# Pool-queue ordering around the expert-row gathers, and clearing the tail of the expert output buffer

A Trainium2 kernel in raw Bass, reviewed for correctness before it was run.

## The reference

~~~python
import math
import jax
import jax.numpy as jnp
from jax import lax
import numpy as np
D_MODEL = 1024
BATCH = 1
SEQ = 512
DEPTH = 2
GRID_W = 64
CTX_LEN = 256
HG_HEADS = 4
HG_DK = 128
HG_DV = 128
HG_WIDTH = HG_HEADS * HG_DK
HG_VWIDTH = HG_HEADS * HG_DV
F_MIN = 1e-30
RET_HEADS = 4
RET_DK = 128
RET_DV = 256
RET_QK = RET_HEADS * RET_DK
RET_V = RET_HEADS * RET_DV
ROPE_BASE = 10000.0
CHUNK = 64
N_GROUPS = 4
EXPERTS_PER_GROUP = 8
N_EXPERTS = N_GROUPS * EXPERTS_PER_GROUP
TOP_K = 2
D_EXPERT = 256
MOE_BLOCK = 128
N_MOD = 6
EPS = 1e-6
IN_SIZES = (HG_WIDTH, HG_WIDTH, HG_WIDTH, HG_VWIDTH, HG_VWIDTH, RET_QK, RET_QK, RET_V, RET_V, D_MODEL, D_MODEL)
D_IN = sum(IN_SIZES)
IN_SPLITS = tuple(int(s) for s in np.cumsum(IN_SIZES)[:-1])
kernel_name = 'hybrid_hgrn2_retention_hmoe_block'
def rms_norm(a, w):
    a32 = a.astype(jnp.float32)
    out = a32 * lax.rsqrt(jnp.mean(a32 * a32, axis=-1, keepdims=True) + EPS) * w.astype(jnp.float32)
    return out.astype(a.dtype)
def modulate(h, shift, scale):
    return h * (1 + scale) + shift
def heads(a, n_heads):
    b, l, w = a.shape
    return a.reshape(b, l, n_heads, w // n_heads).transpose(0, 2, 1, 3)
def merge_heads(o):
    b, h, l, dh = o.shape
    return o.transpose(0, 2, 1, 3).reshape(b, l, h * dh)
def rope_1d(x, pos):
    d = x.shape[-1]
    inv = ROPE_BASE ** (-jnp.arange(0, d, 2, dtype=jnp.float32) / d)
    ang = pos.astype(jnp.float32)[:, None] * inv
    cos, sin = jnp.cos(ang), jnp.sin(ang)
    x1, x2 = jnp.split(x.astype(jnp.float32), 2, axis=-1)
    return jnp.concatenate([x1 * cos - x2 * sin, x1 * sin + x2 * cos], axis=-1).astype(x.dtype)
def rope_2d(x, row_pos, col_pos):
    xr, xc = jnp.split(x, 2, axis=-1)
    return jnp.concatenate([rope_1d(xr, row_pos), rope_1d(xc, col_pos)], axis=-1)
def chunk_recurrence(q, k, v, log_f, s0):
    b_, h_, t_, _ = q.shape
    dv = v.shape[-1]
    dg = log_f.shape[-1]
    n = t_ // CHUNK
    def blocks(a):
        return jnp.moveaxis(a.astype(jnp.float32).reshape(b_, h_, n, CHUNK, a.shape[-1]), 2, 0)
    mask = jnp.tril(jnp.ones((CHUNK, CHUNK), dtype=bool))[:, :, None]
    def step(s, xs):
        qc, kc, vc, gc = xs
        b = jnp.cumsum(gc, axis=2)
        b_last = b[:, :, -1:, :]
        o_inter = jnp.einsum('bhtd,bhde->bhte', qc * jnp.exp(b), s)
        diff = b[:, :, :, None, :] - b[:, :, None, :, :]
        rel = jnp.where(mask, jnp.exp(jnp.minimum(diff, 0.0)), 0.0)
        if dg == 1:
            scores = jnp.einsum('bhtd,bhsd->bhts', qc, kc) * rel[..., 0]
        else:
            scores = jnp.einsum('bhtd,bhsd,bhtsd->bhts', qc, kc, rel)
        o = o_inter + jnp.einsum('bhts,bhse->bhte', scores, vc)
        s_new = s * jnp.exp(b_last[:, :, 0, :])[..., None] + jnp.einsum('bhsd,bhse->bhde', kc * jnp.exp(b_last - b), vc)
        return s_new, o
    s_fin, o = lax.scan(step, s0, (blocks(q), blocks(k), blocks(v), blocks(log_f)))
    return jnp.moveaxis(o, 0, 2).reshape(b_, h_, t_, dv), s_fin
def flip_seq(a):
    return jnp.flip(a, axis=2)
def two_way(ctx_in, lat_in):
    qc, kfc, kbc, vc, gfc, gbc = ctx_in
    ql, kfl, kbl, vl, gfl, gbl = lat_in
    b_, h_, _, dk = qc.shape
    s0 = jnp.zeros((b_, h_, dk, vc.shape[-1]), jnp.float32)
    oc_f, sc_f = chunk_recurrence(qc, kfc, vc, gfc, s0)
    oc_b, sc_b = chunk_recurrence(flip_seq(qc), flip_seq(kbc), flip_seq(vc), flip_seq(gbc), s0)
    ol_f, _ = chunk_recurrence(ql, kfl, vl, gfl, sc_f)
    ol_b, _ = chunk_recurrence(flip_seq(ql), flip_seq(kbl), flip_seq(vl), flip_seq(gbl), sc_b)
    return oc_f + flip_seq(oc_b), ol_f + flip_seq(ol_b)
def hgrn_lower_bounds(logits):
    p = jax.nn.softmax(logits.astype(jnp.float32), axis=0)
    return jnp.clip(jnp.cumsum(p, axis=0) - p[0], 0.0, 1.0 - 1e-6)
def hgrn_forget(z, lb):
    z = z.astype(jnp.float32)
    sig = jax.nn.sigmoid(z)
    f = lb + (1 - lb) * sig
    log_f = jnp.log(jnp.maximum(f, F_MIN))
    k = (1 - lb) * (1 - sig)
    return heads(k, HG_HEADS), heads(log_f, HG_HEADS)
def token_mixer(h, lc, row_pos, col_pos, w_in, lb_f, lb_b, hg_norm_w, ret_logit, ret_gn_w, w_o_hg, w_o_ret, w_out):
    b_, l_, _ = h.shape
    t_ = l_ - lc
    proj = h @ w_in
    hq, hf_f, hf_b, hi, hg, rq, rk, rv, rg, ga, gb = jnp.split(proj, IN_SPLITS, axis=-1)
    q_hg = heads(jax.nn.silu(hq), HG_HEADS) * (HG_DK ** -0.5)
    i_hg = heads(hi, HG_HEADS)
    k_f, lf_f = hgrn_forget(hf_f, lb_f)
    k_b, lf_b = hgrn_forget(hf_b, lb_b)
    parts = (q_hg, k_f, k_b, i_hg, lf_f, lf_b)
    o_hg_c, o_hg_l = two_way([p[:, :, :lc] for p in parts], [p[:, :, lc:] for p in parts])
    o_hg = jnp.concatenate([o_hg_c, o_hg_l], axis=2)
    o_hg = o_hg * lax.rsqrt(jnp.mean(o_hg * o_hg, axis=-1, keepdims=True) + EPS)
    o_hg = merge_heads(o_hg) * hg_norm_w.astype(jnp.float32) * jax.nn.silu(hg.astype(jnp.float32))
    y_hg = o_hg.astype(h.dtype) @ w_o_hg
    q_r = heads(rq, RET_HEADS) * (RET_DK ** -0.5)
    k_r = heads(rk, RET_HEADS)
    v_r = heads(rv, RET_HEADS)
    q_c, q_l = q_r[:, :, :lc], rope_2d(q_r[:, :, lc:], row_pos, col_pos)
    k_c, k_l = k_r[:, :, :lc], rope_2d(k_r[:, :, lc:], row_pos, col_pos)
    log_gamma = jax.nn.log_sigmoid(ret_logit.astype(jnp.float32))
    def decay(direction, length):
        return jnp.broadcast_to(log_gamma[direction][None, :, None, None], (b_, RET_HEADS, length, 1))
    o_r_c, o_r_l = two_way([q_c, k_c, k_c, v_r[:, :, :lc], decay(0, lc), decay(1, lc)],
                           [q_l, k_l, k_l, v_r[:, :, lc:], decay(0, t_), decay(1, t_)])
    o_r = jnp.concatenate([o_r_c, o_r_l], axis=2)
    mu = jnp.mean(o_r, axis=-1, keepdims=True)
    var = jnp.mean(jnp.square(o_r - mu), axis=-1, keepdims=True)
    o_r = merge_heads((o_r - mu) * lax.rsqrt(var + EPS)) * ret_gn_w.astype(jnp.float32)
    o_r = o_r * jax.nn.silu(rg.astype(jnp.float32))
    y_ret = o_r.astype(h.dtype) @ w_o_ret
    y = (jax.nn.sigmoid(ga) * y_hg + jax.nn.sigmoid(gb) * y_ret) @ w_out
    return y[:, :lc], y[:, lc:]
def hierarchical_moe(h, wg, bg, we, be, w_gate, w_up, w_down):
    n_tok, d = h.shape
    h32 = h.astype(jnp.float32)
    g_logits = h32 @ wg.astype(jnp.float32) + bg.astype(jnp.float32)
    g_prob = jax.nn.softmax(g_logits, axis=-1)
    grp = jnp.argmax(g_logits, axis=-1)
    g_val = jnp.take_along_axis(g_prob, grp[:, None], axis=1)
    e_logits = (h32 @ we.astype(jnp.float32) + be.astype(jnp.float32)).reshape(n_tok, N_GROUPS, EXPERTS_PER_GROUP)
    e_in_grp = jnp.take_along_axis(e_logits, grp[:, None, None], axis=1)[:, 0]
    top_val, top_idx = lax.top_k(e_in_grp, TOP_K)
    weights = g_val * jax.nn.softmax(top_val, axis=-1)
    expert = grp[:, None] * EXPERTS_PER_GROUP + top_idx
    n_assign = n_tok * TOP_K
    flat_e = expert.reshape(-1)
    flat_tok = jnp.repeat(jnp.arange(n_tok), TOP_K)
    flat_w = weights.reshape(-1)
    order = jnp.argsort(flat_e)
    e_sorted = flat_e[order]
    tok_sorted = flat_tok[order]
    counts = jnp.bincount(flat_e, length=N_EXPERTS)
    padded = ((counts + MOE_BLOCK - 1) // MOE_BLOCK) * MOE_BLOCK
    seg_start = jnp.cumsum(counts) - counts
    pad_end = jnp.cumsum(padded)
    pad_start = pad_end - padded
    dest = pad_start[e_sorted] + (jnp.arange(n_assign) - seg_start[e_sorted])
    n_blocks = (n_assign + N_EXPERTS * (MOE_BLOCK - 1) + MOE_BLOCK - 1) // MOE_BLOCK
    buf_tok = jnp.full((n_blocks * MOE_BLOCK,), n_tok, jnp.int32).at[dest].set(tok_sorted.astype(jnp.int32))
    block_expert = jnp.minimum(jnp.searchsorted(pad_end, jnp.arange(n_blocks) * MOE_BLOCK, side='right'), N_EXPERTS - 1)
    h_pad = jnp.concatenate([h, jnp.zeros((1, d), h.dtype)], axis=0)
    x_blocks = h_pad[buf_tok].reshape(n_blocks, MOE_BLOCK, d)
    def expert_block(args):
        xb, e = args
        return (jax.nn.silu(xb @ w_gate[e]) * (xb @ w_up[e])) @ w_down[e]
    y_buf = lax.map(expert_block, (x_blocks, block_expert)).reshape(n_blocks * MOE_BLOCK, d)
    y_assign = y_buf[dest] * flat_w[order][:, None].astype(h.dtype)
    return jax.ops.segment_sum(y_assign, tok_sorted, num_segments=n_tok)
def setup_inputs(seed: int = 0) -> dict:
    key = jax.random.key(seed)
    ks = jax.random.split(key, 26)
    f32 = jnp.float32
    d = D_MODEL
    def nrm(k, shape, scale):
        return jax.random.normal(k, shape, f32) * scale
    base_decay_logit = jnp.asarray(np.log(2.0 ** (5 + np.arange(RET_HEADS)) - 1.0), f32)
    return {
        'x': nrm(ks[0], (BATCH, SEQ, d), 1.0),
        'c': nrm(ks[1], (BATCH, d), 1.0),
        'ctx': nrm(ks[2], (BATCH, CTX_LEN, d), 1.0),
        'c_ctx': nrm(ks[3], (d,), 1.0),
        'w_mod': nrm(ks[4], (DEPTH, d, N_MOD * d), 0.5 * d ** -0.5),
        'b_mod': nrm(ks[5], (DEPTH, N_MOD * d), 0.02),
        'norm_mix_w': 1.0 + nrm(ks[6], (DEPTH, d), 0.05),
        'norm_ffn_w': 1.0 + nrm(ks[7], (DEPTH, d), 0.05),
        'w_in': nrm(ks[8], (DEPTH, d, D_IN), d ** -0.5),
        'hgrn_lb_logits': nrm(ks[9], (2, DEPTH, HG_WIDTH), 1.0),
        'hgrn_norm_w': 1.0 + nrm(ks[10], (DEPTH, HG_VWIDTH), 0.05),
        'ret_decay_logit': base_decay_logit + nrm(ks[11], (DEPTH, 2, RET_HEADS), 0.1),
        'ret_gn_w': 1.0 + nrm(ks[12], (DEPTH, RET_V), 0.05),
        'w_o_hgrn': nrm(ks[13], (DEPTH, HG_VWIDTH, d), HG_VWIDTH ** -0.5),
        'w_o_ret': nrm(ks[14], (DEPTH, RET_V, d), RET_V ** -0.5),
        'w_out': nrm(ks[15], (DEPTH, d, d), d ** -0.5),
        'router_group_w': nrm(ks[16], (DEPTH, d, N_GROUPS), d ** -0.5),
        'router_group_b': nrm(ks[17], (DEPTH, N_GROUPS), 0.01),
        'router_expert_w': nrm(ks[18], (DEPTH, d, N_EXPERTS), d ** -0.5),
        'router_expert_b': nrm(ks[19], (DEPTH, N_EXPERTS), 0.01),
        'expert_w_gate': nrm(ks[20], (DEPTH, N_EXPERTS, d, D_EXPERT), d ** -0.5),
        'expert_w_up': nrm(ks[21], (DEPTH, N_EXPERTS, d, D_EXPERT), d ** -0.5),
        'expert_w_down': nrm(ks[22], (DEPTH, N_EXPERTS, D_EXPERT, d), D_EXPERT ** -0.5),
        'final_norm_w': 1.0 + nrm(ks[23], (d,), 0.05),
    }
def reference(x, c, ctx, c_ctx, w_mod, b_mod, norm_mix_w, norm_ffn_w, w_in, hgrn_lb_logits, hgrn_norm_w,
              ret_decay_logit, ret_gn_w, w_o_hgrn, w_o_ret, w_out, router_group_w, router_group_b,
              router_expert_w, router_expert_b, expert_w_gate, expert_w_up, expert_w_down, final_norm_w):
    b_, t_, d = x.shape
    lc = ctx.shape[1]
    ROWS = t_ // GRID_W
    row_pos = jnp.repeat(jnp.arange(ROWS), GRID_W)
    col_pos = jnp.tile(jnp.arange(GRID_W), ROWS)
    lb_fwd = hgrn_lower_bounds(hgrn_lb_logits[0])
    lb_bwd = hgrn_lower_bounds(hgrn_lb_logits[1])
    silu_c = jax.nn.silu(c)
    silu_cc = jax.nn.silu(c_ctx)
    for layer in range(DEPTH):
        mod_x = (silu_c @ w_mod[layer] + b_mod[layer])[:, None, :]
        mod_c = (silu_cc @ w_mod[layer] + b_mod[layer])[None, None, :]
        sh1x, sc1x, g1x, sh2x, sc2x, g2x = jnp.split(mod_x, N_MOD, axis=-1)
        sh1c, sc1c, g1c, sh2c, sc2c, g2c = jnp.split(mod_c, N_MOD, axis=-1)
        h = jnp.concatenate([modulate(rms_norm(ctx, norm_mix_w[layer]), sh1c, sc1c),
                             modulate(rms_norm(x, norm_mix_w[layer]), sh1x, sc1x)], axis=1)
        y_c, y_x = token_mixer(h, lc, row_pos, col_pos, w_in[layer], lb_fwd[layer], lb_bwd[layer],
                               hgrn_norm_w[layer], ret_decay_logit[layer], ret_gn_w[layer],
                               w_o_hgrn[layer], w_o_ret[layer], w_out[layer])
        x = x + g1x * y_x
        moe_args = (router_group_w[layer], router_group_b[layer], router_expert_w[layer], router_expert_b[layer],
                    expert_w_gate[layer], expert_w_up[layer], expert_w_down[layer])
        h_x = modulate(rms_norm(x, norm_ffn_w[layer]), sh2x, sc2x)
        if layer < DEPTH - 1:
            ctx = ctx + g1c * y_c
            h_c = modulate(rms_norm(ctx, norm_ffn_w[layer]), sh2c, sc2c)
            tokens = jnp.concatenate([h_c, h_x], axis=1).reshape(-1, d)
            y = hierarchical_moe(tokens, *moe_args).reshape(b_, lc + t_, d)
            ctx = ctx + g2c * y[:, :lc]
            x = x + g2x * y[:, lc:]
        else:
            y = hierarchical_moe(h_x.reshape(-1, d), *moe_args).reshape(b_, t_, d)
            x = x + g2x * y
    return rms_norm(x, final_norm_w)
_drawn_inputs = setup_inputs
def setup_inputs(seed=0):
    import zlib
    import numpy as np
    out = dict(_drawn_inputs(seed))
    spreads = {}
    factors = {'hgrn_lb_logits': 6.256,
     'hgrn_norm_w': 4.887,
     'ret_gn_w': 4.771,
     'router_group_b': 45.223,
     'router_expert_b': 22.775,
     'norm_ffn_w': 2.721}
    for name, (base, spread) in spreads.items():
        noise = np.random.default_rng([zlib.crc32(name.encode()), seed]).standard_normal(out[name].shape)
        drawn = base * np.exp(spread * noise) if base else spread * noise
        out[name] = jnp.asarray(drawn.astype(out[name].dtype))
    for name, factor in factors.items():
        out[name] = (out[name] * factor).astype(out[name].dtype)
    return out
~~~

## The kernel before

This version passed the check below.

Parts that the change does not touch are left out, as marked.

~~~python
from contextlib import ExitStack
import concourse.bass as bass
from concourse import mybir
F32 = mybir.dt.float32
BF16 = mybir.dt.bfloat16
I32 = mybir.dt.int32
U32 = mybir.dt.uint32
ALU = mybir.AluOpType
ACT = mybir.ActivationFunctionType
AX = mybir.AxisListType
P = 128
D = 1024
KD = D // P
LAT, CTX = 512, 256
TOK = CTX + LAT
TT = TOK // P
DEPTH = 2
SEG = ((0, CTX, 1), (CTX, TOK, 0))
HEADS = 4
DV = 256
C = 64
LEVELS = 6
PART = 256
NPART = TOK // PART
UNITS = HEADS * 2 * NPART
EPS = 1e-6
F_MIN = 1e-30
QSCALE = float(P) ** -0.5
NG, NPG = 4, 8
NE = NG * NPG
DE = 256
BLK = 128
TOPK = 2
NBMAX = NE + TOPK * TOK // BLK
NBMAX += NBMAX % 2
CAP = NBMAX * BLK
XW = TOK + P
GROUPS = [("ff", 512, 0), ("fb", 1024, 0), ("q", 0, 0), ("v", 1536, 1), ("g", 2048, 0),
          ("rq", 2560, 0), ("rk", 3072, 0), ("rv0", 3584, 1), ("rv1", 4096, 1), ("rg0", 4608, 0), ("rg1", 5120, 0),
          ("ga0", 5632, 0), ("ga1", 6144, 0), ("gb0", 6656, 0), ("gb1", 7168, 0)]
NHG = 5
TILES = [(g, m) for g, (_, _, tm) in enumerate(GROUPS) for m in range(TT // 2 if tm else 4)]
TILES_HG = sum(1 for g, _ in TILES if g < NHG)
STEPS = len(TILES) - TILES_HG
SCR = {"rq": 0, "rk": 4, "rg0": 8, "rg1": 12, "ga0": 16, "ga1": 20, "gb0": 24, "gb1": 28}
UNIT_AT = {u * STEPS // UNITS: u for u in range(UNITS)}
NMOD = 6 * D // 512
USES = NMOD + len(GROUPS) + 4
V_BMOD, V_MIX, V_FFN, V_HGN, V_GN, V_FIN, V_RB, V_LB, V_N = 0, 48, 56, 64, 68, 76, 84, 85, 101
PER_LAYER = {}
# ... lines 51 to 67 left out
def build(nc, a):
    with ExitStack() as ctx:
        def sb(name, shape, dt=F32):
            return ctx.enter_context(nc.sbuf_tensor(name, shape, dt))
        sems = {}
        def sem(name):
            if name not in sems:
                sems[name] = ctx.enter_context(nc.semaphore(name))
            return sems[name]
        def after(name, L, n):
            return sem(name), L * PER_LAYER.get(name, 0) + n
        xT = sb("xT", [P, KD, TOK])
        hT = sb("hT", [P, KD, TOK])
        ring = sb("ring", [P, 2, KD, 512])
        cst = sb("cst", [P, 2 * P + 2 * 7 * C])
        ident, meanw = cst[:, 0:P], cst[:, P:2 * P]
        masks = [cst[:, 2 * P + i * 7 * C:2 * P + (i + 1) * 7 * C].rearrange("p (l t) -> p l t", l=7) for i in range(2)]
        eps = sb("eps", [P, 1])
        ccrow = sb("ccrow", [16, P])
        cT = sb("cT", [P, 16])
        vrow = sb("vrow", [V_N, P])
        vec = sb("vec", [P, V_N])
        modT = sb("modT", [P, 48, 2])
        amod = sb("amod", [P, 2, KD, 2])
        lbm = sb("lbm", [P, 4, 8])
        dec = sb("dec", [P, 6, 8])
        wrt = sb("wrt", [P, KD, NG + NE])
        AR = 29000
        arena = sb("arena", [P, AR])
        def ar(off, n, **kw):
            assert off + n <= AR
# ... lines 99 to 103 left out
        hq = ar(0, 3072, a=4)
        sig = [ar(3072, 3072, a=4), ar(6144, 3072, a=4)]
        hv = ar(9216, 3072, a=TT)
        hgate = ar(12288, 3072, a=4)
        E = ar(15360, 8 * PART, a=8)
        QL = ar(17408, 7 * PART, a=7)
        KL = ar(19200, 7 * PART, a=7)
        Pc = ar(20992, 4 * (C + 1), a=4)
        ff = ar(21252, PART)
        kk = ar(21508, PART)
        gg = ar(21764, 4 * (C + 1), a=4)
        keep = ar(22024, 4 * (C + 1), a=4)
        msk = ar(22284, 7 * C, a=7)
        scT = ar(22732, C)
        kTs = ar(22796, P)
        S = ar(22924, 3 * P, a=3)
        oacc = ar(23308, TT * P, a=TT)
        stage = [ar(24076, 1024), ar(25100, 1024)]
        junk = ar(26124, P)
        ss = ar(26252, 16)
        rgate = ar(15360, 6144, a=8)
        rqk = [ar(0, 1536, a=2), ar(1536, 1536, a=2)]
        rv = [ar(3072, 1536, a=TT), ar(4608, 1536, a=TT)]
        rtmp = ar(6144, LAT)
        PT = ar(6656, 3584)
        Wd = ar(10240, XW)
        Dc = ar(11136, XW)
        rc = ar(21504, 2 * LAT + P + 3 * XW)
        cosT, sinT, perm = rc[:, 0:512], rc[:, 512:1024], rc[:, 1024:1152]
        XX, XP, XN = [rc[:, 1152 + i * XW:1152 + (i + 1) * XW] for i in range(3)]
        on = ar(25344, 512, a=2)
        wtmp = ar(25856, XW)
        dtmp = ar(26752, XW)
        rst = ar(27648, 64)
        merged = ar(0, 6144, a=8)
        gab = [ar(6144, 1536, a=2), ar(7680, 1536, a=2)]
        ytmp = ar(9216, TOK)
        WE = [ar(i * 6144, 6144) for i in range(2)]
        XB = [ar(12288 + i * 1024, 1024) for i in range(2)]
        XT = [ar(14336 + i * 1024, 1024, a=8) for i in range(2)]
        sg = [ar(16384 + i * 256, 256) for i in range(2)]
        hid = [ar(16896 + i * 256, 256) for i in range(2)]
        hidT = [ar(17408 + i * 256, 256, a=2) for i in range(2)]
        YB = [ar(17920 + i * 1024, 1024) for i in range(2)]
        mc = ar(20000, P + NBMAX * NE + NE + NBMAX)
        tri, jm = mc[:, 0:P], mc[:, P:P + NBMAX * NE].rearrange("p (j e) -> p j e", e=NE)
        io = mc[:, P + NBMAX * NE:P + NBMAX * NE + NE]
        lgT = ar(21700, TOK)
        Lg = ar(22470, TT * 36, a=TT)
        ro = ar(22700, 2300)
        hstg = [ar(25000, 1024), ar(26024, 1024)]
        trib = sb("trib", [P, 2 * P], BF16)
        Mb = sb("Mb", [P, TT, NE], BF16)
        u8 = sb("u8", [P, 2 * TT, 8], U32)
        slots = sb("slots", [P, 4, TT], U32)
        tokid = sb("tokid", [P, TT], I32)
        idx0 = sb("idx0", [P, NBMAX], I32)
        idxs = sb("idxs", [P, NBMAX], I32)
        idxc = sb("idxc", [P, 2], I32)
        ebi = sb("ebi", [1, NBMAX + 2], I32)
        ps = ctx.enter_context(nc.psum_tensor("ps", [P, 8, 512], F32))
        def pair(b):
            return ps[:, b:b + 2, :].rearrange("p b n -> p (b n)")
        def tokens(b):
            return pair(b)[:, 256:1024]
        def dram(name, shape, dt=F32):
            return nc.dram_tensor(name, shape, dt, kind="Internal").ap()
        scr = dram("scr", (32, P, TOK))
        scrv = dram("scrv", (TOK, 1024))
        hrow = dram("hrow", (TOK, D))
        yrow = dram("yrow", (CAP, D))
        idxd = [dram(f"idxd{i}", (CAP, 1), I32) for i in range(DEPTH)]
        def uses(L):
            out = [a["w_mod"][L][:, g * 512:(g + 1) * 512] for g in range(NMOD)]
            out += [a["w_in"][L][:, c:c + 512] for _, c, _ in GROUPS]
            out += [a[n][L][:, c:c + 512] for n in ("w_o_ret", "w_out") for c in (0, 512)]
            return [x.rearrange("(k p) n -> p k n", p=P) for x in out]
        def used(L, n):
            if n < NMOD:
                return after("mod_mm", L, n + 1)
            n -= NMOD
            if n < len(GROUPS):
                return after("proj_mm", L, 1 + max(i for i, (g, _) in enumerate(TILES) if g == n))
            n -= len(GROUPS)
            return after("y_mm", L, 4 * (n + 1)) if n < 2 else after("out_mm", L, 4 * (n - 1))
        stream = [(L, n, x) for L in range(DEPTH) for n, x in enumerate(uses(L))]
        def ring_ready(eng, L, n):
            i = L * USES + n
            eng.wait_ge(sem(f"ring{i % 2}"), 16 * (i // 2 + 1))
        def reg_wait(eng, s, v, least=1):
            eng.wait_ge(s, v)
            if not isinstance(v, int):
                eng.wait_ge(s, least)
        def ret_transposes(pe, L, i):
            pe.wait_ge(*after("ro_ev", L, i + 1))
            if i >= 2:
                pe.wait_ge(*after("rg_done", L, i - 1))
            for e in range(2):
                mm = pe.transpose(ps[:, 6 + i % 2, e * P:(e + 1) * P], on[:, i % 2, e * P:(e + 1) * P], ident)
            mm.then_inc(sem("roT_mm"), 1)
        def head_gate(dve, L, h):
            dve.wait_ge(*after("oT_mm", L, h + 1))
            dve.scalar_tensor_tensor(out=hgate[:, h, :], in0=pair(6)[:, 0:TOK], scalar=vec[:, V_HGN + h:V_HGN + h + 1],
# ... lines 207 to 217 left out
        def _(sp):
# ... lines 219 to 231 left out
            for L in range(DEPTH):
# ... lines 233 to 250 left out
                for k, (g, m) in enumerate(TILES):
                    i = k - TILES_HG
                    if i >= 0:
                        sp.wait_ge(*after("proj_ev", L, k + 1))
                        name, _, tm = GROUPS[g]
                        if tm:
                            c0 = 512 if name == "rv1" else 0
                            dst = scrv[2 * m * P:(2 * m + 2) * P, c0:c0 + 512].rearrange("(b p) n -> p b n", p=P)
                            src = stage[i % 2].rearrange("p (b n) -> p b n", b=2)
                        else:
                            dst, src = scr[SCR[name] + m], stage[i % 2][:, 0:TOK]
                        sp.dma_start(dst, src).then_inc(sem(f"spill{i % 2}"), 16)
                    if k + 1 == len(TILES) or TILES[k + 1][0] != g:
# ... lines 264 to 298 left out
                sp.wait_ge(*after("plan", L, 1))
                npairs = sp.value_load(ebi[0:1, NBMAX:NBMAX + 1], min_val=NE // 2, max_val=NBMAX // 2)
                last = sp.value_load(ebi[0:1, NBMAX + 1:NBMAX + 2], min_val=NE - 2, max_val=NBMAX - 2)
                def weights(i, b, which):
                    e = sp.value_load(ebi[0:1, bass.ds(2 * i + b, 1)], min_val=0, max_val=NE - 1)
# ... lines 304 to 314 left out
                def stores(i, b, j):
                    reg_wait(sp, sem(f"yev_a{L}"), 2 * i + b + 1)
                    reg_wait(sp, sem(f"yev_v{L}"), 2 * i + b + 1)
                    dst = yrow[bass.ds(j * BLK, BLK), :]
                    sp.dma_start(dst, YB[b]).then_inc(sem(f"yst{b}_{L}"), 16)
                for b in range(2):
                    weights(0, b, 0)
                    weights(0, b, 1)
                with sp.Fori(1, npairs) as i:
                    for b in range(2):
                        weights(i, b, 0)
# ... lines 326 to 328 left out
                for b in range(2):
                    sp.wait_ge(sem(f"yev_a{L}"), last + b + 1)
                    sp.wait_ge(sem(f"yev_v{L}"), last + b + 1)
                    sp.dma_start(yrow[bass.ds((last + b) * BLK, BLK), :], YB[b]).then_inc(sem(f"yst{b}_{L}"), 16)
            for t in range(LAT // P):
                sp.wait_ge(sem("o_ev"), t + 1)
# ... lines 335 to 338 left out
        def _(pe):
# ... lines 340 to 359 left out
            for L in range(DEPTH):
# ... lines 361 to 534 left out
                pe.wait_ge(*after("hstg", L, TT))
                npairs = pe.value_load(ebi[0:1, NBMAX:NBMAX + 1], min_val=NE // 2, max_val=NBMAX // 2)
                def blocks(i):
                    first = isinstance(i, int)
                    for b in range(2):
                        j = 2 * i + b
                        reg_wait(pe, sem(f"xg{b}_{L}"), 16 * i + 16, 16)
                        if not first or b:
                            reg_wait(pe, sem(f"xt_a{L}"), j)
                            reg_wait(pe, sem(f"xt_v{L}"), j)
                        for k in range(KD):
                            mm = pe.transpose(pair(0)[:, k * P:(k + 1) * P], XB[b][:, k:D:KD], ident)
                        mm.then_inc(sem(f"xt_mm{L}"), 1)
                    for b in range(2):
                        j = 2 * i + b
                        reg_wait(pe, sem(f"wgu{b}_{L}"), 32 * i + 32, 32)
                        reg_wait(pe, sem(f"xt_a{L}"), j + 1)
                        reg_wait(pe, sem(f"xt_v{L}"), j + 1)
                        for k in range(KD):
                            mm = pe.matmul(ps[:, 2 + b, :], XT[b][:, k, :], WE[b][:, k * 512:(k + 1) * 512], start=k == 0,
                                           stop=k == KD - 1)
                        mm.then_inc(sem(f"g_mm{L}"), 1)
                    for b in range(2):
                        j = 2 * i + b
                        reg_wait(pe, sem(f"hid{L}"), j + 1)
                        for k in range(2):
                            mm = pe.transpose(ps[:, 4, k * P:(k + 1) * P], hid[b][:, k:DE:2], ident)
                        mm.then_inc(sem(f"ht_mm{L}"), 1)
                        reg_wait(pe, sem(f"hidT{L}"), j + 1)
                        reg_wait(pe, sem(f"wd{b}_{L}"), 16 * i + 16, 16)
                        if not first or b:
                            reg_wait(pe, sem(f"yev_a{L}"), j)
                            reg_wait(pe, sem(f"yev_v{L}"), j)
                        for n in range(2):
                            for k in range(2):
# ... lines 570 to 573 left out
                blocks(0)
                with pe.Fori(1, npairs) as i:
                    blocks(i)
                for t in range(TT):
# ... lines 578 to 594 left out
        def _(act):
# ... lines 596 to 602 left out
                    act.activation(hT[:, m, :], xT[:, m, :], ACT.Square).then_inc(sem(f"sq{tag}"), 1)
            def norm_rstd(tag, L):
                act.wait_ge(*after(f"ms{tag}", L, 1))
                link(act.activation(rstd, tokens(0), ACT.Ln, bias=eps[:]))
                act.activation(rstd, rstd, ACT.Exp, scale=-0.5).then_inc(sem(f"rstd{tag}"), 1)
            def norm_shift(tag, L, shift, T=SEG):
                n = 0
                for m in range(KD):
                    for s0, s1, s in T:
                        n += 1
                        act.wait_ge(*after(f"hm{tag}", L, n))
                        act.activation(hT[:, m, s0:s1], hT[:, m, s0:s1], ACT.Identity,
                                       bias=modT[:, shift * 8 + m, s:s + 1]).then_inc(sem(f"h{tag}"), 1)
            act.wait_ge(sem("init"), 1)
            act.wait_ge(sem("cc_mm"), 1)
            act.activation(cT[:], ps[:, 7, 0:16], ACT.Silu).then_inc(sem("cT"), 1)
            act.wait_ge(sem("cT"), 1)
            act.activation(eps[:], eps[:], ACT.Copy).then_inc(sem("cT"), 1)
            for L in range(DEPTH):
                for g in range(NMOD):
                    act.wait_ge(*after("mod_mm", L, g + 1))
                    act.activation(mrow[0:2, g * 512:(g + 1) * 512], ps[0:2, 4 + g % 2, :], ACT.Copy).then_inc(sem("mod_ev"), 1)
                act.wait_ge(*after("pre", L, 3))
                act.activation(lbm[:, 0, :], lbm[:, 0, :], ACT.Exp).then_inc(sem("pre_a"), 1)
                act.activation(lbm[:, 1, :], lbm[:, 1, :], ACT.Exp).then_inc(sem("pre_a"), 1)
                link(act.activation(dec[:, 1, :], dec[:, 1, :], ACT.Exp, scale=-1.0))
                act.activation(dec[:, 1, :], dec[:, 1, :], ACT.Ln, bias=1.0).then_inc(sem("pre_a"), 1)
                act.wait_ge(sem("x_cp"), KD)
                if L:
                    act.wait_ge(*after("x_end", L - 1, KD * TT))
                norm_squares("_mix", L)
                norm_rstd("_mix", L)
                act.wait_ge(*after("amod", L, 1))
                norm_shift("_mix", L, 0)
                def unit_log(u):
                    act.wait_ge(*after("f", L, u + 1))
                    act.activation(gg[:, :, 1:C + 1], ff.rearrange("p (c t) -> p c t", t=C), ACT.Ln).then_inc(sem("lnf"), 1)
                def unit_exp(u):
                    act.wait_ge(*after("dd", L, u + 1))
                    act.activation(E, E, ACT.Exp).then_inc(sem("ee"), 1)
                def head_norm(h):
                    act.wait_ge(*after("o_evh", L, 12 * (h + 1)))
                    for t in range(TT):
                        link(act.activation(junk, oacc[:, t, :], ACT.Square, accum_out=ss[:, t:t + 1]))
                    link(act.activation(ss[:, 8:8 + TT], ss[:, 0:TT], ACT.Ln, scale=1.0 / P, bias=eps[:]))
                    act.activation(ss[:, 8:8 + TT], ss[:, 8:8 + TT], ACT.Exp, scale=-0.5).then_inc(sem("hr"), 1)
                for k, (g, m) in enumerate(TILES):
                    name, _, tm = GROUPS[g]
                    b = 2 * (k % 2)
                    st = k - TILES_HG
                    if st == 0:
                        unit_log(0)
                        unit_exp(0)
                    act.wait_ge(*after("proj_mm", L, k + 1))
                    src = tokens(b)
                    if name in ("ff", "fb"):
                        ins = act.activation(sig[name == "fb"][:, m, :], src, ACT.Sigmoid)
                    elif name == "q":
                        ins = act.activation(hq[:, m, :], src, ACT.Silu)
                    elif name == "g":
                        ins = act.activation(hgate[:, m, :], src, ACT.Silu)
                    elif name == "v":
                        ins = act.activation(hv[:, 2 * m:2 * m + 2, :], ps[:, b:b + 2, :], ACT.Copy)
                    else:
                        if st >= 2:
                            act.wait_ge(*after(f"spill{st % 2}", L, 16 * (st // 2)))
                        fn = {"rg": ACT.Silu, "ga": ACT.Sigmoid, "gb": ACT.Sigmoid}.get(name[:2], ACT.Copy)
                        if tm:
                            ins = act.activation(stage[st % 2], pair(b), fn)
                        else:
                            ins = act.activation(stage[st % 2][:, 0:TOK], src, fn, scale=QSCALE if name == "rq" else 1.0)
                    ins.then_inc(sem("proj_ev"), 1)
                    if st in UNIT_AT:
                        u = UNIT_AT[st]
                        if u + 1 < UNITS:
                            unit_log(u + 1)
                            unit_exp(u + 1)
                        if u % 6 == 5:
                            head_norm(u // 6)
                act.wait_ge(*after("rc_ld", L, 32))
                act.wait_ge(*after("hgate", L, HEADS))
                for h in range(HEADS):
                    lf, lb = dec[:, 3, h:h + 1], dec[:, 3, 4 + h:5 + h]
                    if h:
                        act.wait_ge(*after("rsc_ev", L, 8 * h))
                    act.activation(Wd, XP, ACT.Exp, scale=lf).then_inc(sem("dt"), 1)
                    act.activation(wtmp, XN, ACT.Exp, scale=lb).then_inc(sem("dt"), 1)
                    act.activation(Dc, XX, ACT.Exp, scale=lf, bias=dec[:, 4, h:h + 1]).then_inc(sem("dt"), 1)
                    act.activation(dtmp, XX, ACT.Exp, scale=dec[:, 5, 4 + h:5 + h], bias=dec[:, 4, 4 + h:5 + h]).then_inc(sem("dt"), 1)
                    for t in range(TT):
                        i = TT * h + t
                        act.wait_ge(*after("rvar", L, i + 1))
                        r = rst[:, 32 + 4 * (i % 2):33 + 4 * (i % 2)]
                        link(act.activation(r, rst[:, 17 + 4 * (i % 2):18 + 4 * (i % 2)], ACT.Ln, bias=eps[:]))
                        act.activation(r, r, ACT.Exp, scale=-0.5).then_inc(sem("rr"), 1)
                act.wait_ge(*after("x_mid", L, 2 * KD))
                norm_squares("_ffn", L)
                norm_rstd("_ffn", L)
                norm_shift("_ffn", L, 3)
                act.wait_ge(*after("lg_mm", L, 1))
                act.activation(lgT[0:36, :], tokens(2)[0:36, :], ACT.Identity, bias=vec[0:36, V_RB:V_RB + 1]).then_inc(sem("lgT"), 1)
                for t in range(TT):
                    act.wait_ge(*after("hrow_mm", L, t + 1))
# ... lines 706 to 711 left out
                act.wait_ge(*after("plan", L, 1))
                npairs = act.value_load(ebi[0:1, NBMAX:NBMAX + 1], min_val=NE // 2, max_val=NBMAX // 2)
                def blocks(i):
                    first = isinstance(i, int)
                    for b in range(2):
                        j = 2 * i + b
                        if not first:
                            reg_wait(act, sem(f"g_mm{L}"), j - 1)
                        reg_wait(act, sem(f"xt_mm{L}"), j + 1)
                        act.activation(XT[b][:, 0:4, :], ps[:, 0, :].rearrange("p (k t) -> p k t", k=4), ACT.Copy).then_inc(sem(f"xt_a{L}"), 1)
                    for b in range(2):
                        j = 2 * i + b
                        if not first:
                            reg_wait(act, sem(f"hid{L}"), j - 1)
                        reg_wait(act, sem(f"g_mm{L}"), j + 1)
                        act.activation(sg[b], ps[:, 2 + b, 0:DE], ACT.Silu).then_inc(sem(f"sg{L}"), 1)
                    for b in range(2):
                        j = 2 * i + b
                        if not first:
                            reg_wait(act, sem(f"yst{b}_{L}"), 16 * i, 16)
                        reg_wait(act, sem(f"d_mm{L}"), j + 1)
                        act.activation(YB[b][:, 0:512], ps[:, 5, :], ACT.Copy).then_inc(sem(f"yev_a{L}"), 1)
                blocks(0)
                with act.Fori(1, npairs) as i:
                    blocks(i)
            act.wait_ge(*after("x_end", DEPTH - 1, KD * TT))
# ... lines 738 to 745 left out
        def _(dve):
# ... lines 747 to 764 left out
            for L in range(DEPTH):
# ... lines 766 to 971 left out
                sl = r_(1410, 4 * TT, a=4)
                ebf = r_(1440, NBMAX + 2)
                link(dve.memset(pad, -3.0e38))
                link(dve.tensor_copy(pad[:, :, 0:NG], Lg[:, :, 0:NG]))
# ... lines 976 to 1019 left out
                for n in range(1, TT):
                    link(dve.tensor_scalar(bs, cnt, float(n * BLK), None, ALU.is_gt))
                    link(dve.tensor_tensor(nb, nb, bs, ALU.add))
                link(dve.tensor_tensor_scan(inc, one32, nb, 0.0, ALU.mult, ALU.add))
                link(dve.tensor_tensor(bs, inc, nb, ALU.subtract))
                for c0 in range(0, NBMAX, NBMAX // 2):
                    n2 = NBMAX // 2
                    jt = r_(1500, n2 * NE, a=n2)
                    link(dve.tensor_tensor(jt, jm[:, c0:c0 + n2, :], inc.unsqueeze(1).to_broadcast([P, n2, NE]), ALU.is_ge))
                    link(dve.tensor_reduce(ebf[:, c0:c0 + n2], jt, AX.X, ALU.add))
                link(dve.tensor_scalar(ebf[:, 0:NBMAX], ebf[:, 0:NBMAX], float(NE - 1), None, ALU.min))
                hb = mc[:, P + NBMAX * NE + NE:P + NBMAX * NE + NE + NBMAX]
                link(dve.tensor_tensor(hb, hb, inc[:, NE - 1:NE].to_broadcast([P, NBMAX]), ALU.is_lt))
                link(dve.tensor_reduce(ebf[:, NBMAX:NBMAX + 1], hb[:, 0:NBMAX:2], AX.X, ALU.add))
                link(dve.tensor_scalar(ebf[:, NBMAX + 1:NBMAX + 2], ebf[:, NBMAX:NBMAX + 1], 2.0, -2.0, ALU.mult, ALU.add))
                dve.tensor_copy(ebi[0:1, :], ebf[0:1, :]).then_inc(sem("plan"), 1)
                for i, O in enumerate((O1, O2)):
                    for dst, tab in ((rk, rank), (bb, bs.unsqueeze(1).to_broadcast([P, TT, NE]))):
                        t4 = tmp4.rearrange("p (a b) -> p a b", a=TT)
                        link(dve.tensor_tensor(t4, O, tab, ALU.mult))
                        link(dve.tensor_reduce(dst[:, i, :], t4, AX.X, ALU.add))
                link(dve.tensor_scalar(rj, rk, float(BLK), None, ALU.is_ge))
                for n in range(2, TT):
                    link(dve.tensor_scalar(t6, rk, float(n * BLK), None, ALU.is_ge))
                    link(dve.tensor_tensor(rj, rj, t6, ALU.add))
                link(dve.tensor_tensor(bb, bb, rj, ALU.add))
                link(dve.tensor_scalar(rj, rj, float(-BLK), None, ALU.mult))
                link(dve.tensor_tensor(rk, rk, rj, ALU.add))
                link(dve.tensor_scalar(t6, bb, float(BLK), None, ALU.mult))
                link(dve.tensor_tensor(sl[:, 0:2, :], t6, rk, ALU.add))
                link(dve.tensor_scalar(t6, rk, float(NBMAX), None, ALU.mult))
                link(dve.tensor_tensor(sl[:, 2:4, :], t6, bb, ALU.add))
                dve.tensor_copy(slots[:], sl).then_inc(sem("slots"), 1)
                npairs = dve.value_load(ebi[0:1, NBMAX:NBMAX + 1], min_val=NE // 2, max_val=NBMAX // 2)
                def blocks(i):
                    first = isinstance(i, int)
                    for b in range(2):
                        j = 2 * i + b
                        if not first:
                            reg_wait(dve, sem(f"g_mm{L}"), j - 1)
                        reg_wait(dve, sem(f"xt_mm{L}"), j + 1)
                        dve.tensor_copy(XT[b][:, 4:8, :], ps[:, 1, :].rearrange("p (k t) -> p k t", k=4)).then_inc(sem(f"xt_v{L}"), 1)
                    for b in range(2):
                        j = 2 * i + b
                        reg_wait(dve, sem(f"sg{L}"), j + 1)
                        if not first:
                            reg_wait(dve, sem(f"ht_mm{L}"), j - 1)
                        dve.tensor_tensor(hid[b], ps[:, 2 + b, DE:2 * DE], sg[b], ALU.mult).then_inc(sem(f"hid{L}"), 1)
                    for b in range(2):
                        j = 2 * i + b
                        reg_wait(dve, sem(f"ht_mm{L}"), j + 1)
                        dve.tensor_copy(hidT[b], ps[:, 4, 0:256].rearrange("p (k t) -> p k t", k=2)).then_inc(sem(f"hidT{L}"), 1)
                        if not first:
                            reg_wait(dve, sem(f"yst{b}_{L}"), 16 * i, 16)
                        reg_wait(dve, sem(f"d_mm{L}"), j + 1)
                        dve.tensor_copy(YB[b][:, 512:1024], ps[:, 6, :]).then_inc(sem(f"yev_v{L}"), 1)
                blocks(0)
                with dve.Fori(1, npairs) as i:
                    blocks(i)
                for t in range(TT):
                    s = 1 if t < CTX // P else 0
                    dve.wait_ge(*after(f"yg{t % 2}", L, 32 * (t // 2 + 1)))
                    if t >= 2:
                        dve.wait_ge(*after("yc_mm", L, t - 1))
                    y = WE[t % 2]
                    dve.tensor_scalar(XB[t % 2], y[:, 0:D], w12[:, 0, t:t + 1], None, ALU.mult).then_inc(sem("yc"), 1)
                    dve.wait_ge(*after("yc", L, 2 * t + 1))
                    dve.scalar_tensor_tensor(out=XB[t % 2], in0=y[:, D:2 * D], scalar=w12[:, 1, t:t + 1], in1=XB[t % 2],
                                             op0=ALU.mult, op1=ALU.add).then_inc(sem("yc"), 1)
                    dve.wait_ge(*after("yc_mm", L, t + 1))
                    for m in range(KD):
                        x = xT[:, m, t * P:(t + 1) * P]
                        dve.scalar_tensor_tensor(out=x, in0=pair(2 * (t % 2))[:, m * P:(m + 1) * P], scalar=modT[:, 40 + m, s:s + 1],
                                                 in1=x, op0=ALU.mult, op1=ALU.add).then_inc(sem("x_end"), 1)
                dve.wait_ge(*after("x_end", L, KD * TT))
                dve.memset(gg[:, 0, 0:1], 0.0).then_inc(sem("final_vec"), 1)
                dve.wait_ge(*after("final_vec", L, 1))
            dve.wait_ge(sem("rstd_fin"), 1)
            for m in range(KD):
                for s0, s1, s in SEG:
                    dve.scalar_tensor_tensor(out=hT[:, m, s0:s1], in0=xT[:, m, s0:s1], scalar=vec[:, V_FIN + m:V_FIN + m + 1],
                                             in1=rstd[:, s0:s1], op0=ALU.mult, op1=ALU.mult).then_inc(sem("h_fin"), 1)
        @block.gpsimd
        def _(pool):
            pool.iota(tokid[:], pattern=[[P, TT]], base=0, channel_multiplier=1).then_inc(sem("tokid"), 1)
            for L in range(DEPTH):
                pool.memset(idx0[:], 0).then_inc(sem("idx0"), 1)
                for u in range(UNITS):
                    h, d, n, part = unit(u)
                    pool.wait_ge(*after("ee", L, u + 1))
                    pool.wait_ge(*after("k", L, u + 1))
                    if u:
                        pool.wait_ge(*after("o_mmh", L, 2 * u))
                    pool.tensor_tensor(KL, E[:, 1 - d:8 - d, :], kk.unsqueeze(1).to_broadcast([P, 7, PART]),
                                       ALU.mult).then_inc(sem("kl"), 1)
                pool.wait_ge(*after("slots", L, 1))
                pool.wait_ge(*after("idx_clr", L, 16))
                pool.wait_ge(sem("tokid"), 1)
                for t in range(TT):
                    for i in range(2):
                        pool.indirect_dma_start(
                            out=idxd[L], out_offset=bass.IndirectOffsetOnAxis(ap=slots[:, 2 + i, t:t + 1], axis=0),
                            in_=tokid[:, t:t + 1], in_offset=None).then_inc(sem("idx_sc"), 16)
                pool.wait_ge(*after("idxs", L, 16))
                for i in range(2):
                    pool.wait_ge(*after(f"hrow{i}", L, 16 * (TT // 2)))
                npairs = pool.value_load(ebi[0:1, NBMAX:NBMAX + 1], min_val=NE // 2, max_val=NBMAX // 2)
                def blocks(i):
                    for b in range(2):
                        j = 2 * i + b
                        if not isinstance(i, int):
                            reg_wait(pool, sem(f"xt_mm{L}"), j - 1)
                        pool.tensor_copy(idxc[:, b:b + 1], idxs[:, bass.ds(j, 1)]).then_inc(sem(f"idxc{L}"), 1)
                        reg_wait(pool, sem(f"idxc{L}"), j + 1)
                        pool.indirect_dma_start(
                            out=XB[b], out_offset=None, in_=hrow,
                            in_offset=bass.IndirectOffsetOnAxis(ap=idxc[:, b:b + 1].bitcast(U32), axis=0)).then_inc(sem(f"xg{b}_{L}"), 16)
                blocks(0)
                with pool.Fori(1, npairs) as i:
                    blocks(i)
                for b in range(2):
                    reg_wait(pool, sem(f"yst{b}_{L}"), 16 * npairs, 16)
                for t in range(TT):
                    if t >= 2:
                        pool.wait_ge(*after("yc", L, 2 * (t - 1)))
                    for i in range(2):
                        pool.indirect_dma_start(
                            out=WE[t % 2][:, i * D:(i + 1) * D], out_offset=None, in_=yrow,
                            in_offset=bass.IndirectOffsetOnAxis(ap=slots[:, i, t:t + 1], axis=0)).then_inc(sem(f"yg{t % 2}"), 16)
def HEADS_S(u, n):
    scan, part = divmod(u, NPART)
    return 13 * scan + 1 + 4 * part + n
SCORES = [(s, CTX, TOK) for s in range(0, TOK, P)] + [(s, 0, CTX) for s in range(0, CTX, P)]
PT_AT = [sum(q1 - q0 for _, q0, q1 in SCORES[:n]) for n in range(len(SCORES))]
_INS = ["x", "c", "ctx", "c_ctx", "w_mod", "b_mod", "norm_mix_w", "norm_ffn_w", "w_in", "hgrn_lb_logits", "hgrn_norm_w",
        "ret_decay_logit", "ret_gn_w", "w_o_hgrn", "w_o_ret", "w_out", "router_group_w", "router_group_b",
        "router_expert_w", "router_expert_b", "expert_w_gate", "expert_w_up", "expert_w_down", "final_norm_w"]
def tables():
    import numpy as np
    f = np.float32
    cst = np.zeros((P, 2 * P + 2 * 7 * C), f)
    cst[:, 0:P] = np.eye(P)
    cst[:, P:2 * P] = 1.0 / D
    s, t = np.meshgrid(np.arange(C), np.arange(C), indexing="ij")
    for d in range(2):
        m = np.zeros((C, 7, C), f)
        for l in range(LEVELS):
            w = C >> l
            same = s // w == t // w
            first, second = (s, t) if d == 0 else (t, s)
            m[:, l, :] = same & (first % w < w // 2) & (second % w >= w // 2)
        m[:, 6, :] = np.eye(C) * QSCALE
        cst[:, 2 * P + d * 7 * C:2 * P + (d + 1) * 7 * C] = np.tile(m.reshape(C, -1), (2, 1))
    rc = np.zeros((P, 2 * LAT + P + 3 * XW), f)
    pos = np.arange(LAT)
    inv = (10000.0 ** (-np.arange(0, 64, 2, dtype=f) / f(64))).astype(f)
    for half, x in enumerate((pos // 64, pos % 64)):
        ang = (inv[:, None] * x[None, :].astype(f)).astype(f)
        for i, sign in ((0, -1.0), (1, 1.0)):
            r = slice(64 * half + 32 * i, 64 * half + 32 * (i + 1))
            rc[r, 0:512] = np.cos(ang)
            rc[r, 512:1024] = sign * np.sin(ang)
    for i in range(P):
        rc[i ^ 32, 1024 + i] = 1.0
    xx = np.arange(XW)[None, :] - 384 - np.arange(P)[:, None]
    rc[:, 1152:1152 + XW] = xx
    rc[:, 1152 + XW:1152 + 2 * XW] = np.maximum(xx, 0)
    rc[:, 1152 + 2 * XW:] = np.maximum(-xx, 0)
    mc = np.zeros((P, P + NBMAX * NE + NE + NBMAX), f)
    mc[:, 0:P] = np.triu(np.ones((P, P)), 1)
    mc[:, P:P + NBMAX * NE] = np.repeat(np.arange(NBMAX), NE)[None, :]
    mc[:, P + NBMAX * NE:P + NBMAX * NE + NE] = np.arange(NE)[None, :]
    mc[:, P + NBMAX * NE + NE:] = np.arange(NBMAX)[None, :]
    return {"cst": cst, "rc": rc, "mc": mc}
def kernel(**inputs):
# ... lines 1195 to 1202 left out
    for name, x in data.items():
        arrays[f"in_{name}"] = x
        aps[name] = nc.dram_tensor(f"in_{name}", x.shape, _mybir.dt.from_np(x.dtype), kind="ExternalInput").ap()
    aps["out"] = nc.dram_tensor("out_0", (1, LAT, D), _mybir.dt.float32, kind="ExternalOutput").ap()
# ... lines 1207 to 1210 left out
~~~

## The change

The expert output buffer `yrow` has 44 blocks, but a run with few block pairs writes only the first ones. Pool now zeroes a stage buffer at start and copies it over blocks 32 to 43, so that every row of `yrow` holds defined data before any gather names the tensor. ScalarE waits for those copies before the stage buffer gets its normal use. On Pool, the register-valued waits that stand directly before an indirect DMA are now followed by a tiny add on a private scratch tile, which replaces the second, constant wait.

~~~diff
--- before.py
+++ after.py
@@ -151,8 +151,9 @@
         lgT = ar(21700, TOK)
         Lg = ar(22470, TT * 36, a=TT)
         ro = ar(22700, 2300)
         hstg = [ar(25000, 1024), ar(26024, 1024)]
+        nil = sb("nil", [P, 2])
         trib = sb("trib", [P, 2 * P], BF16)
         Mb = sb("Mb", [P, TT, NE], BF16)
         u8 = sb("u8", [P, 2 * TT, 8], U32)
         slots = sb("slots", [P, 4, TT], U32)
@@ -650,8 +651,10 @@
                     name, _, tm = GROUPS[g]
                     b = 2 * (k % 2)
                     st = k - TILES_HG
                     if st == 0:
+                        if L == 0:
+                            act.wait_ge(sem("yclr"), 16 * (NBMAX - NE))
                         unit_log(0)
                         unit_exp(0)
                     act.wait_ge(*after("proj_mm", L, k + 1))
                     src = tokens(b)
@@ -1100,8 +1103,16 @@
                     dve.scalar_tensor_tensor(out=hT[:, m, s0:s1], in0=xT[:, m, s0:s1], scalar=vec[:, V_FIN + m:V_FIN + m + 1],
                                              in1=rstd[:, s0:s1], op0=ALU.mult, op1=ALU.mult).then_inc(sem("h_fin"), 1)
         @block.gpsimd
         def _(pool):
+            def after_wait(s, v):
+                pool.wait_ge(s, v)
+                pool.tensor_tensor(nil[:, 1:2], nil[:, 0:1], nil[:, 0:1], ALU.add)
+            pool.memset(nil[:], 0.0).then_inc(sem("clr"), 1)
+            pool.memset(stage[0], 0.0).then_inc(sem("clr"), 1)
+            pool.wait_ge(sem("clr"), 2)
+            for j in range(NE, NBMAX):
+                pool.dma_start(yrow[j * BLK:(j + 1) * BLK, :], stage[0]).then_inc(sem("yclr"), 16)
             pool.iota(tokid[:], pattern=[[P, TT]], base=0, channel_multiplier=1).then_inc(sem("tokid"), 1)
             for L in range(DEPTH):
                 pool.memset(idx0[:], 0).then_inc(sem("idx0"), 1)
                 for u in range(UNITS):
@@ -1129,17 +1140,17 @@
                         j = 2 * i + b
                         if not isinstance(i, int):
                             reg_wait(pool, sem(f"xt_mm{L}"), j - 1)
                         pool.tensor_copy(idxc[:, b:b + 1], idxs[:, bass.ds(j, 1)]).then_inc(sem(f"idxc{L}"), 1)
-                        reg_wait(pool, sem(f"idxc{L}"), j + 1)
+                        after_wait(sem(f"idxc{L}"), j + 1)
                         pool.indirect_dma_start(
                             out=XB[b], out_offset=None, in_=hrow,
                             in_offset=bass.IndirectOffsetOnAxis(ap=idxc[:, b:b + 1].bitcast(U32), axis=0)).then_inc(sem(f"xg{b}_{L}"), 16)
                 blocks(0)
                 with pool.Fori(1, npairs) as i:
                     blocks(i)
                 for b in range(2):
-                    reg_wait(pool, sem(f"yst{b}_{L}"), 16 * npairs, 16)
+                    after_wait(sem(f"yst{b}_{L}"), 16 * npairs)
                 for t in range(TT):
                     if t >= 2:
                         pool.wait_ge(*after("yc", L, 2 * (t - 1)))
                     for i in range(2):
~~~

## The check

The check is the build for the chip, then a run in the instruction-level simulator with its race detector on. The run must end, and the outputs must be finite and agree with the reference within bounds. The ways it can end:

A. it passes
B. a data race: two accesses to the same memory (SBUF, PSUM or DRAM) that nothing orders, a PSUM bank conflict among them
C. a semaphore race: a wait that different increments can meet, or an increment or clear that is not ordered with a wait and can change what the wait sees
D. deadlock or hang: instructions wait on each other for ever, whether the build finds the cycle, the simulator stops, or the run times out
E. NaN or inf turns up in an output or on the way
F. wrong values: finite, but they differ from the reference by more than the check allows
G. a read of memory that was never written or still holds another tile's data, or an access out of bounds
H. the build refuses the kernel: no space, an operand or instruction that the hardware rules do not allow, or a check of the builder such as low-precision accumulation
I. the chip stops the program with an error

## The review, before the run

**Riskiest: the waits that lost their constant partner.** `reg_wait` issued the register wait and then a constant one. `after_wait` issues only `pool.wait_ge(s, v)` and a small add.
- The index wait asks for `idxc >= j+1`. Copy number j gives exactly that count, so the gather cannot read `idxc` early.
- The store wait asks for `16 * npairs` on each `yst{b}`. SP makes one store per pair and per b: `npairs - 1` in its loop and one after it. The threshold is the full total.
- The constant 1 or 16 never exceeded the register value, so blocking is unchanged.
- It remains whether the race detector credits a bare register wait. The passing version already relies on one: `sp.wait_ge(sem(f"yev_a{L}"), last + b + 1)`, with no constant wait beside it, orders ScalarE's last `YB[b]` write before SP's DMA. That is good evidence, though it is SP and not Pool.

**Second: the scratch tile `nil`.** Every `after_wait` reads column 0 and writes column 1, so no add reads another add's result. Both columns are set by the memset, and `pool.wait_ge(sem("clr"), 2)` covers it.
- Inside `blocks`, a later index copy separates consecutive adds. Its `idxc` count is waited on before the next add, which orders them if Pool completes in program order.
- After the loop, the adds behind `yst0` and `yst1` write `nil[:, 1:2]` back to back. No semaphore shows the first one complete.
- This is a same-engine write after write on the same partitions. Each Q7 core serves its own 16 partitions in turn, and nobody reads the value. Only a detector that refuses unsynchronised same-engine overwrites would object. This is the place that deserves the least trust.

**Stage buffer.** `stage[0]` occupies arena columns 24076 to 25100. Its neighbours `oacc` (ending at 24076) and `stage[1]` (from 25100) do not overlap it.
- `rc` (21504 to 25344) does overlap, but it belongs to the retention phase after the spills.
- The memset is waited on through `clr` before the copies read the buffer.
- The first ScalarE write to `stage[0]` is at `st == 0`. It now follows `act.wait_ge(sem("yclr"), 16 * (NBMAX - NE))`.
- The definitions of `mrow` and `rstd` are not shown. An overlap there would race with the unguarded memset at start, but a low or top arena offset is likelier.

**Counts.** `NBMAX` is 32 + 12 = 44, already even. Twelve copies add 192 to `yclr`, and the wait is 192, so no partial mix of completions can satisfy it. `clr` gets two increments and is waited at 2. Neither semaphore is reused in layer 1, and the ScalarE wait is under `if L == 0`.

**`yrow` ordering.** The clears write blocks 32 to 43, and SP may store into the same blocks later. ScalarE waits for `yclr` before it can raise `yev_a{L}`, and SP waits for `yev_a` before any store. The clears therefore finish first. The final gathers follow `yst`, which follows the stores.

**Deadlock.** The clears depend only on Pool's own memsets. ScalarE's wait therefore cannot close a cycle. Pool starts its `ee` waits after issuing the DMAs.

**Shapes and engines.** `yrow[j * BLK:(j + 1) * BLK, :]` and `stage[0]` are both 128 x 1024 fp32. The add is fp32 in SBUF, with no PSUM operand on Pool.

**Space.** The visible SBUF tensors total about 207,950 bytes per partition before padding. The Trainium skill page "SBUF — State Buffer" gives about 208 KiB usable, or 212,992 bytes. Eight more bytes fit. Two more semaphores should also fit.

**Numerics.** Valid slots never name unwritten blocks, so zeroing the tail changes no result. The adds produce 0.

Chances: A 60%, B 27%, C 3%, D 2%, E 1%, F 2%, G 2%, H 2%, I 1%.
Forecast: A.

## The result

The version failed with a data race.

~~~text
RaceCondition: Single-core race (core 0)
WRITE(nil) without proper synchronization with prior op WRITE(nil) which is Pool instruction #152, but this WRITE is only synchronized with Pool instructions through #151.
Prior Instruction I-14354 :  PL TensorTensor wait:S[idxc0]>=R[Pool_tmp_14351] out=[dt.float32@nil_set+1:[[2, 128], [1, 1]]] in=[dt.float32@nil_set:[[2, 128], [1, 1]], dt.float32@nil_set:[[2, 128], [1, 1]]] op=AluOpType.add 
Current Instruction I-14363 :  PL TensorTensor wait:S[yst0_0]>=R[Pool_tmp_14360] out=[dt.float32@nil_set+1:[[2, 128], [1, 1]]] in=[dt.float32@nil_set:[[2, 128], [1, 1]], dt.float32@nil_set:[[2, 128], [1, 1]]] op=AluOpType.add 
~~~

## The repair

A later version passed the same check. Against the failing version:

~~~diff
--- before.py
+++ after.py
@@ -146,19 +146,19 @@
         hidT = [ar(17408 + i * 256, 256, a=2) for i in range(2)]
         YB = [ar(17920 + i * 1024, 1024) for i in range(2)]
         mc = ar(20000, P + NBMAX * NE + NE + NBMAX)
         tri, jm = mc[:, 0:P], mc[:, P:P + NBMAX * NE].rearrange("p (j e) -> p j e", e=NE)
         io = mc[:, P + NBMAX * NE:P + NBMAX * NE + NE]
         lgT = ar(21700, TOK)
         Lg = ar(22470, TT * 36, a=TT)
         ro = ar(22700, 2300)
         hstg = [ar(25000, 1024), ar(26024, 1024)]
-        nil = sb("nil", [P, 2])
+        nil = sb("nil", [P, 4])
         trib = sb("trib", [P, 2 * P], BF16)
         Mb = sb("Mb", [P, TT, NE], BF16)
         u8 = sb("u8", [P, 2 * TT, 8], U32)
         slots = sb("slots", [P, 4, TT], U32)
         tokid = sb("tokid", [P, TT], I32)
         idx0 = sb("idx0", [P, NBMAX], I32)
         idxs = sb("idxs", [P, NBMAX], I32)
         idxc = sb("idxc", [P, 2], I32)
         ebi = sb("ebi", [1, NBMAX + 2], I32)
@@ -1098,21 +1098,21 @@
                 dve.memset(gg[:, 0, 0:1], 0.0).then_inc(sem("final_vec"), 1)
                 dve.wait_ge(*after("final_vec", L, 1))
             dve.wait_ge(sem("rstd_fin"), 1)
             for m in range(KD):
                 for s0, s1, s in SEG:
                     dve.scalar_tensor_tensor(out=hT[:, m, s0:s1], in0=xT[:, m, s0:s1], scalar=vec[:, V_FIN + m:V_FIN + m + 1],
                                              in1=rstd[:, s0:s1], op0=ALU.mult, op1=ALU.mult).then_inc(sem("h_fin"), 1)
         @block.gpsimd
         def _(pool):
-            def after_wait(s, v):
+            def after_wait(s, v, c=1):
                 pool.wait_ge(s, v)
-                pool.tensor_tensor(nil[:, 1:2], nil[:, 0:1], nil[:, 0:1], ALU.add)
+                pool.tensor_tensor(nil[:, c:c + 1], nil[:, 0:1], nil[:, 0:1], ALU.add)
             pool.memset(nil[:], 0.0).then_inc(sem("clr"), 1)
             pool.memset(stage[0], 0.0).then_inc(sem("clr"), 1)
             pool.wait_ge(sem("clr"), 2)
             for j in range(NE, NBMAX):
                 pool.dma_start(yrow[j * BLK:(j + 1) * BLK, :], stage[0]).then_inc(sem("yclr"), 16)
             pool.iota(tokid[:], pattern=[[P, TT]], base=0, channel_multiplier=1).then_inc(sem("tokid"), 1)
             for L in range(DEPTH):
                 pool.memset(idx0[:], 0).then_inc(sem("idx0"), 1)
                 for u in range(UNITS):
@@ -1143,19 +1143,19 @@
                         pool.tensor_copy(idxc[:, b:b + 1], idxs[:, bass.ds(j, 1)]).then_inc(sem(f"idxc{L}"), 1)
                         after_wait(sem(f"idxc{L}"), j + 1)
                         pool.indirect_dma_start(
                             out=XB[b], out_offset=None, in_=hrow,
                             in_offset=bass.IndirectOffsetOnAxis(ap=idxc[:, b:b + 1].bitcast(U32), axis=0)).then_inc(sem(f"xg{b}_{L}"), 16)
                 blocks(0)
                 with pool.Fori(1, npairs) as i:
                     blocks(i)
                 for b in range(2):
-                    after_wait(sem(f"yst{b}_{L}"), 16 * npairs)
+                    after_wait(sem(f"yst{b}_{L}"), 16 * npairs, 2 + b)
                 for t in range(TT):
                     if t >= 2:
                         pool.wait_ge(*after("yc", L, 2 * (t - 1)))
                     for i in range(2):
                         pool.indirect_dma_start(
                             out=WE[t % 2][:, i * D:(i + 1) * D], out_offset=None, in_=yrow,
                             in_offset=bass.IndirectOffsetOnAxis(ap=slots[:, i, t:t + 1], axis=0)).then_inc(sem(f"yg{t % 2}"), 16)
 def HEADS_S(u, n):
     scan, part = divmod(u, NPART)
~~~

## Which parts matter

Each of these was run through the same check:

- only the part of the repair at lines 155 to 155 (from `nil = sb("nil", [P, 2])`) of the failing version: failed with a data race, as before
- only the part of the repair at lines 1107 to 1109 (from `def after_wait(s, v):`) of the failing version: failed with a data race, as before
- the repair without its part at lines 155 to 155 (from `nil = sb("nil", [P, 2])`) of the failing version: was refused by the build ("IndexError: slice (Some(2), Some(3), None) for dimension 1 is out of range [0, 2] for [128, 2] /   line 1218, in kernel: build(nc, aps) /   line 1105, in build: @block.gpsimd")
- the repair without its part at lines 1152 to 1152 (from `after_wait(sem(f"yst{b}_{L}"), 16 * npairs)`) of the failing version: failed with a data race, as before

## Why

**The fault.** `after_wait` puts its add on one fixed column for every call:

`pool.tensor_tensor(nil[:, 1:2], nil[:, 0:1], nil[:, 0:1], ALU.add)`

The add has no `then_inc`, so no increment of its own reports that it finished. In this kernel its completion is shown, where it is shown, by a later Pool compute instruction that does increment and is waited on.

**Inside `blocks` this works by luck of the neighbours.** Each trip runs copy, add, gather for b = 0, then copy, add, gather for b = 1. Each copy increments `idxc`, and the next add waits on that count. The wait shows the copy complete, and with it the earlier add. This carries over from one trip to the next.

**At loop exit the pattern breaks.** After the last trip's b = 1 add comes a gather, then the loop ends. The next Pool write to `nil` is the add behind `after_wait(sem(f"yst{b}_{L}"), 16 * npairs)` with b = 0. No `idxc` copy stands between the two adds.

The tool names exactly this pair. The prior instruction waits on `idxc0` against a register. `blocks(0)` has integer counts, so this add belongs to the loop. Any earlier loop add is covered by a later copy, which leaves the b = 1 add of the final trip in layer 0. The current instruction waits on `yst0_0`. Both write `nil_set+1`.

The final b = 1 add is #152. Its own wait proves the copy just before it, which fits "only synchronized with Pool instructions through #151". The message does not name #151, so that is an inference.

The `yst0` wait does not help. Its last increment descends from work that needed the last gathers. The final gather is issued after the add, but it carries no proof that the add completed. The message shows that the detector gives no such credit.

The adds behind `yst0` and `yst1` form a second pair with the same defect, since nothing between them reports the first one complete. The run stopped before reaching it.

**The repair.** `after_wait` takes a column `c`, and the call after the loop passes `2 + b`. The loop adds keep column 1, and the two store waits use columns 2 and 3, so neither pair overlaps any more. In layer 1 the same columns are written again, but `idxc` copies that were waited on lie between.

The runs of parts fit the three edits working only together; the repair without the new parameter was not run, but its call would pass one argument more than `after_wait` takes.
- The wider `nil` alone failed as before, because every call still wrote column 1.
- The new parameter alone failed as before, because its default is 1.
- The repair without the call-site edit failed with the same kind of race.
- The repair without the wider `nil` was refused with an `IndexError`, since column 2 does not exist in a two-column tile.

So the call site removes the conflict, and the other two edits make it legal. Every edit belongs to the cure.

The repair adds no ordering. It removes the shared destination, which is a real removal of the conflict and not a suppressed check. An increment on the add with a wait before the next one should also serve; not run.

**Not involved.** The clearing of `yrow`, the `yclr` wait and the dropped constant waits are unchanged in the version that passed. The evidence does not settle whether the small adds are needed at all, nor what effect dropping the constant waits had by itself.

## On a chip

Probably only the checker objects: both adds write 0.0 to a column that nothing reads, so either order leaves the same bytes. The Trainium skill page "GPSIMD Engine Reference" says each Q7 core serves its own 16 partitions and starts an instruction after finishing its share of the one before, and both adds cover the same partitions. No run on a chip is shown.

## The review in hindsight

The review came to the right tile and called it the place that deserves the least trust, then forecast A with B at 27%. The step that went wrong is the weight given to "Only a detector that refuses unsynchronised same-engine overwrites would object." The forecast took it as likely that this detector would let such an overwrite pass, on the ground that Pool works in order and nobody reads the value. The detector asked whether something proves the first write complete.

The kernel gave signs that point to that rule, though the waits on memsets and copies also guard reads and the definition of `link` is not printed. Pool waits on its own memsets with `pool.wait_ge(sem("clr"), 2)` and on its own copies through `idxc`. ScalarE wraps each overwrite of `junk` in `link(...)`, although the loop's printed lines never read `junk`.

The pair was also slightly misplaced. The review closed the loop with "a later index copy separates consecutive adds" and looked next at the adds behind `yst0` and `yst1`. The first conflict is one step earlier, between the last b = 1 add in the loop and the `yst0` add, where no copy follows. Stepping over the loop exit would have shown it.

The counts, the `yclr` chain and the argument about the dropped constant waits were consistent with the version that later passed.

## What to carry to other kernels

When a helper writes a scratch tile, list its calls in program order, across loop exits too, and ask for each pair on the same bytes which waited-on semaphore or explicit drain proves the earlier write complete. Except between TensorE matmuls, program order on one engine did not count as proof in this check, even for a value that nothing reads. An instruction without an increment needs some later instruction to show that it finished: here a later Pool compute instruction with a waited-on increment did, a later DMA issued from Pool did not, and that cover can end at the last trip of a loop. Separate scratch columns for the calls with no such cover between them were enough for this check.
